# A change to a kernel

A Trainium2 kernel in Tile. Each change is traced through the code before it is run; then its result is given, and at the end why.

## The inputs

From the reference program:

~~~python
D_MODEL = 1024
BATCH = 1
SEQ = 2048
DEPTH = 1
D_MIX = D_MODEL
ATT_HEADS = 8
HEAD_DIM = 64
D_ATT = ATT_HEADS * HEAD_DIM
D_CONV = D_MIX - D_ATT
DILATED_PATTERNS = ((128, 1), (512, 4), (2048, 16))
ROPE_THETA = 500000.0
ROT_DIM = HEAD_DIM // 4
CONV_WIDTH = 31
N_MEM = 256
XATT_HEADS = 4
XATT_HEAD_DIM = D_MODEL // XATT_HEADS
D_FF = 4 * D_MODEL
D_IN = 3 * D_ATT + 2 * D_CONV
EPS = 1e-6
NEG_INF = -1e30
kernel_name = "hybrid_dilated_swa_conformer_encoder"
_drawn_inputs = setup_inputs
def setup_inputs(seed: int = 0) -> dict:
    key = jax.random.key(seed)
    ks = jax.random.split(key, 20)
    f32 = jnp.float32
    def w(k, shape, fan_in):
        return jax.random.normal(k, shape, f32) * (fan_in ** -0.5)
    def gain(k, shape):
        return 1.0 + 0.02 * jax.random.normal(k, shape, f32)
    return {
        "x": jax.random.normal(ks[0], (BATCH, SEQ, D_MODEL), f32),
        "mem": jax.random.normal(ks[1], (BATCH, N_MEM, D_MODEL), f32),
        "norm_mix_g": gain(ks[2], (DEPTH, D_MODEL)),
        "w_in": w(ks[3], (DEPTH, D_MODEL, D_IN), D_MODEL),
        "conv_w": w(ks[4], (DEPTH, CONV_WIDTH, D_CONV), CONV_WIDTH),
        "conv_b": 0.02 * jax.random.normal(ks[5], (DEPTH, D_CONV), f32),
        "conv_ln_g": gain(ks[6], (DEPTH, D_CONV)),
        "conv_ln_b": 0.02 * jax.random.normal(ks[7], (DEPTH, D_CONV), f32),
        "w_out": w(ks[8], (DEPTH, D_MIX, D_MODEL), D_MIX),
        "norm_x_g": gain(ks[9], (DEPTH, D_MODEL)),
        "norm_mem_g": gain(ks[10], (DEPTH, D_MODEL)),
        "w_xq": w(ks[11], (DEPTH, D_MODEL, D_MODEL), D_MODEL),
        "w_xk": w(ks[12], (DEPTH, D_MODEL, D_MODEL), D_MODEL),
        "w_xv": w(ks[13], (DEPTH, D_MODEL, D_MODEL), D_MODEL),
        "w_xo": w(ks[14], (DEPTH, D_MODEL, D_MODEL), D_MODEL),
        "norm_mlp_g": gain(ks[15], (DEPTH, D_MODEL)),
        "w_up": w(ks[16], (DEPTH, D_MODEL, D_FF), D_MODEL),
        "w_down": w(ks[17], (DEPTH, D_FF, D_MODEL), D_FF),
        "norm_final_g": gain(ks[18], (D_MODEL,)),
    }
def setup_inputs(seed=0):
    import zlib
    import numpy as np
    out = dict(_drawn_inputs(seed))
    spreads = {}
    factors = {'norm_mix_g': 5.658,
     'conv_b': 3.518,
     'conv_ln_g': 5.356,
     'conv_ln_b': 6.51,
     'norm_x_g': 8.0,
     'norm_mem_g': 8.0,
     'norm_mlp_g': 9.89,
     'norm_final_g': 8.463}
    for name, (base, spread) in spreads.items():
        noise = np.random.default_rng([zlib.crc32(name.encode()), seed]).standard_normal(out[name].shape)
        drawn = base * np.exp(spread * noise) if base else spread * noise
        out[name] = __import__('jax').numpy.asarray(drawn.astype(out[name].dtype))
    for name, factor in factors.items():
        out[name] = (out[name] * factor).astype(out[name].dtype)
    return out
~~~

## The kernel

This version passes the check below. Parts that the changes do not touch are left out, as marked.

~~~python
import math
from contextlib import ExitStack
from itertools import chain
import numpy as np
import concourse.bass as bass
from concourse import mybir
from concourse.masks import make_identity
F32 = mybir.dt.float32
F32R = mybir.dt.float32r
F16 = mybir.dt.float16
BF16 = mybir.dt.bfloat16
I32 = mybir.dt.int32
AF = mybir.ActivationFunctionType
ALU = mybir.AluOpType
AX = mybir.AxisListType
PSUM = bass.MemoryType.PSUM
DRAM = bass.MemoryType.DRAM
P = 128
S = 2048
D = 1024
H = 8
HD = 64
DATT = 512
DCONV = 512
CW = 31
NMEM = 256
XH = 4
DFF = 4096
EPS = 1e-6
BIG = 1e30
KC = D // P
NG = S // 512
PADI = 16
ROW = 66
VW = 130
VR = 8 * VW
GV = {"mix": 0, "x": 8, "mlp": 16, "final": 24, "conv_b": 32, "ln_g": 36, "ln_b": 40}
def f(ap):
    return ap.bitcast(F32)
def hybrid_layer(ctx, tc, A, out):
    nc = tc.nc
    ACT, DVE, POOL, PE = nc.scalar, nc.vector, nc.gpsimd, nc.tensor
    def pool(name, space=None, stack=ctx, side="left"):
        kw = {"reuse_waits": "tile", "side": side} if space is None else {"space": space}
        return stack.enter_context(tc.tile_pool(name=name, bufs=1, **kw))
    def dma(o, i):
        nc.sync.dma_start(o, i)
    dr = pool("dram", DRAM)
    cst = pool("cst")
    psp = pool("psp", PSUM)
    banks = {"mm": (0, 1, 2), "a": (3, 4), "b": (5, 6), "c": (7,), "S": (3, 4, 7), "T": (5, 6, 2), "O": (0, 1)}
    turn = dict.fromkeys(banks, 0)
    def ps(kind, name, shape=(P, 512), dtype=F32):
        bank = banks[kind][turn[kind] % len(banks[kind])]
        turn[kind] += 1
        return psp.tile(list(shape), dtype, tag=f"bank{bank}", name=name)
    krot = dr.tile([2, 2, H, 8, 2560], F32R, name="krot")
    krest = dr.tile([2, 384, 2560], F32R, name="krest")
    qrot = dr.tile([2, 2, H, 8, S], F32R, name="qrot")
    qrest = dr.tile([2, 384, S], F32R, name="qrest")
    vscr = dr.tile([16, 160, VR], F16, name="vscr")
    vscr1 = dr.tile([17, 16, 8, VR], F16, name="vscr1")
    uscr = [dr.tile([P, 2080], F32, name=f"uscr{c}") for c in range(4)]
    xscr = [dr.tile([P, S], F32, name=f"xscr{k}") for k in range(KC)]
    cscr = [dr.tile([P, S], F32, name=f"cscr{c}") for c in range(4)]
    oscr = [[dr.tile([S, 2 * ROW], F32, name=f"oscr{p}_{q}") for q in range(3)] for p in range(4)]
    cat = [dr.tile([P, S], F32, name=f"cat{k}") for k in range(KC)]
    ascr = [dr.tile([D, NMEM], F32, name=f"ascr{h}") for h in range(XH)]
    bscr = dr.tile([XH * NMEM, D], F32, name="bscr")
    hscr = [dr.tile([P, S], F32, name=f"hscr{k}") for k in range(KC)]
    ident = cst.tile([P, P], F32, name="ident")
    make_identity(nc, ident)
    ones = cst.tile([P, 4], F32, name="ones")
    DVE.memset(ones, 1.0)
    zero = cst.tile([P, 64], F32, name="zero")
    DVE.memset(zero, 0.0)
    mhalf = cst.tile([P, 1], F32, name="mhalf")
    DVE.memset(mhalf, -0.5)
    gv = cst.tile([P, 64], F32, name="gv")
    gm = cst.tile([P, 8], F32, name="gm")
    vinv = cst.tile([P, 4], F32, name="vinv")
    cw = cst.tile([P, 4, 32], F32, name="cw")
    lin = ExitStack()
    def setup0():
        mvec = t2("mvec", F32, (8, P))
        dma(mvec, A["norm_mem_g"][0].rearrange("(k p) -> k p", p=P))
        pm = ps("c", "pmvec")
        PE.transpose(pm[:, 0:8], mvec, ident[0:8, 0:8])
        ACT.copy(gm, pm[:, 0:8])
    def setup():
        vecs, cwn = t2("vecs", F32, (64, P)), t2("cwn", F32, (32, DCONV))
        DVE.memset(vecs, 0.0)
        DVE.memset(cwn, 0.0)
        for nm, key in (("norm_mix_g", "mix"), ("norm_x_g", "x"), ("norm_mlp_g", "mlp"),
                        ("conv_b", "conv_b"), ("conv_ln_g", "ln_g"), ("conv_ln_b", "ln_b")):
            v = A[nm][0].rearrange("(k p) -> k p", p=P)
            dma(vecs[GV[key]:GV[key] + v.shape[0], :], v)
        dma(vecs[GV["final"]:GV["final"] + 8, :], A["norm_final_g"].rearrange("(k p) -> k p", p=P))
        dma(cwn[0:CW, :], A["conv_w"][0])
        pv = ps("c", "pvec")
        PE.transpose(pv[:, 0:64], vecs, ident[0:64, 0:64])
        for c in range(4):
            PE.transpose(pv[:, 64 + 32 * c:96 + 32 * c], cwn[:, c * P:(c + 1) * P], ident[0:32, 0:32])
        ACT.copy(gv, pv[:, 0:64])
        ACT.copy(cw.rearrange("p a b -> p (a b)"), pv[:, 64:192])
    def gain(key, k):
        if key == "mem":
            return gm[:, k:k + 1]
        c = GV[key] + k
        return gv[:, c:c + 1]
    def rstd_col(dst, ss_ps, n, stat):
        v = stat.tile([P, 8], F32, tag="st_v", name="st_v", bufs=2)
        t = stat.tile([P, 8], F32, tag="st_t", name="st_t", bufs=2)
        DVE.tensor_scalar(v[:, :n], ss_ps, 1.0 / D, EPS, op0=ALU.mult, op1=ALU.add)
        newton_rsqrt(dst, v[:, :n], t[:, :n])
    def newton_rsqrt(dst, v, t):
        POOL.tensor_tensor(dst, v, mhalf.to_broadcast([P, v.shape[1]]), op=ALU.pow)
        DVE.tensor_tensor(t, dst, dst, op=ALU.mult)
        DVE.scalar_tensor_tensor(t, t, -0.5, v, op0=ALU.mult, op1=ALU.mult)
        DVE.scalar_tensor_tensor(dst, t, 1.5, dst, op0=ALU.add, op1=ALU.mult)
    def bcast_rows(dst_ps, col, n):
        for j in range(n):
            PE.transpose(dst_ps[:, j * P:(j + 1) * P], col[:, j:j + 1].to_broadcast([P, P]), ident)
    def wsplit(wp, src, name, bufs=2, shape=(P, 8, P), lo_eng=None):
        raw = wp.tile(list(shape), F32, tag="raw", name=f"raw_{name}", bufs=2)
        dma(raw, src) if not isinstance(src, list) else [dma(raw[s0], s1) for s0, s1 in src]
        return wsplit2(wp, raw, name, bufs, shape, lo_eng)
    def wsplit2(wp, raw, name, bufs=2, shape=(P, 8, P), lo_eng=None):
        hi = wp.tile(list(shape), F32R, tag="whi", name=f"whi_{name}", bufs=bufs)
        lo = wp.tile(list(shape), F32R, tag="wlo", name=f"wlo_{name}", bufs=bufs)
        ACT.copy(hi, raw)
        (lo_eng or DVE).tensor_tensor(lo, raw, f(hi), op=ALU.subtract)
        return hi, lo
    def wcols(w, c0, n=P, rows=None):
        v = w.rearrange("(k p) m -> p k m", p=P)
        return v[:, :, c0:c0 + n] if rows is None else v[:, rows[0]:rows[1], c0:c0 + n]
    def mm3(o, lh, ll, rh, rl, first, last):
        PE.matmul(o, lh, rh, start=first, stop=False)
        PE.matmul(o, lh, rl, start=False, stop=False)
        PE.matmul(o, ll, rh, start=False, stop=last)
    w_in, w_out = A["w_in"][0], A["w_out"][0]
    w_xq, w_xk, w_xv, w_xo = (A[n][0] for n in ("w_xq", "w_xk", "w_xv", "w_xo"))
    w_up, w_down = A["w_up"][0], A["w_down"][0]
    wp = pool("w_early", stack=lin)
    def conv_unit(c, n, alloc):
        u = alloc("u", (P, 542), f"cu{c}_{n}")
        dma(u, uscr[c][:, 512 * n:512 * n + 542])
        acc = alloc("acc", (P, 512), f"cacc{c}_{n}")
        DVE.tensor_scalar(acc, u[:, 0:512], cw[:, c, 0:1], gain("conv_b", c), op0=ALU.mult, op1=ALU.add)
        for t in range(1, CW):
            DVE.scalar_tensor_tensor(acc, u[:, t:t + 512], cw[:, c, t:t + 1], acc, op0=ALU.mult, op1=ALU.add)
        dma(cscr[c][:, 512 * n:512 * (n + 1)], acc)
    def conv_ln(n, alloc):
        sl = slice(512 * n, 512 * (n + 1))
        cs = []
        for c in range(4):
            t = alloc(f"cs{c}", F32, f"lc{n}_{c}")
            dma(t, cscr[c][:, sl])
            cs.append(t)
        sm = alloc("sum", F32, f"lsum{n}")
        q = alloc("q", F32, f"lq{n}")
        col = [alloc(f"col{i}", F32, f"lcol{n}{i}", (P, 4)) for i in range(3)]
        def colsum(key):
            pc = ps("c", f"lps{n}{key}")
            for j in range(4):
                PE.matmul(pc[:, j:j + 1], sm[:, j * P:(j + 1) * P], ones[:, 0:1], start=True, stop=True)
            return pc[:, 0:4]
        DVE.tensor_tensor(sm, cs[0], cs[1], op=ALU.add)
        DVE.tensor_tensor(sm, sm, cs[2], op=ALU.add)
        DVE.tensor_tensor(sm, sm, cs[3], op=ALU.add)
        DVE.tensor_scalar(col[0], colsum("m"), -1.0 / DCONV, None, op0=ALU.mult)
        rb = ps("c", f"lrb{n}")
        bcast_rows(rb, col[0], 4)
        for c in range(4):
            DVE.tensor_tensor(cs[c], cs[c], rb, op=ALU.add)
        ACT.activation(sm, cs[0], AF.Square)
        for c in range(1, 4):
            ACT.activation(q, cs[c], AF.Square)
            DVE.tensor_tensor(sm, sm, q, op=ALU.add)
        DVE.tensor_scalar(col[1], colsum("v"), 1.0 / DCONV, EPS, op0=ALU.mult, op1=ALU.add)
        newton_rsqrt(col[0], col[1], col[2])
        rb2 = ps("c", f"lrc{n}")
        bcast_rows(rb2, col[0], 4)
        for c in range(4):
            DVE.tensor_tensor(cs[c], cs[c], rb2, op=ALU.mult)
        for c in range(4):
            ACT.activation(cs[c], cs[c], AF.Silu, bias=gain("ln_b", c), scale=gain("ln_g", c))
        for c in range(4):
            dma(cat[4 + c][:, sl], cs[c])
    xna = [pool("x0", stack=lin)] + [pool(f"x{n}", stack=lin, side="right") for n in (1, 2, 3)]
    XH_ = {}
    XL_ = {}
    def xpool(part, i, n, name, shape=(P, 2, 512), dtype=F32R):
        return xna[n].tile(list(shape), dtype, tag=f"x{part}{i}_{n}", name=name)
    def xtiles(n):
        for i in range(KC // 2):
            for part, dst in (("h", XH_), ("l", XL_)):
                t = xpool(part, i, n, f"x{part}{i}_{n}")
                dst[2 * i, n], dst[2 * i + 1, n] = t[:, 0], t[:, 1]
    def load_nat(sp, src, name):
        t = [sp.tile([P, 512], F32, tag="nat", name=f"{name}_{e}", bufs=12) for e in range(2)]
        for e in range(2):
            dma(t[e], src[:, 512 * e:512 * e + 512])
        return t
    def nat_cols(t, k):
        return t[k // 4][:, (k % 4) * P:(k % 4 + 1) * P]
    def sumsq(sp, t, ss, j, n):
        for e in range(2):
            q = sp.tile([P, 512], BF16, tag="junk", name="junk", bufs=1)
            ACT.activation(q, t[e], AF.Square, accum_out=ss[:, n * e + j:n * e + j + 1])
    def rstd_nat(sp, nat, name):
        n = len(nat)
        ss = sp.tile([P, 8], F32, tag="ss", name=f"ss{name}", bufs=2)
        for j in range(n):
            sumsq(sp, nat[j], ss, j, n)
        r = sp.tile([P, 4], F32, tag="rs", name=f"rs{name}", bufs=2)
        DVE.tensor_tensor(ss[:, 0:n], ss[:, 0:n], ss[:, n:2 * n], op=ALU.add)
        rstd_col(r[:, 0:n], ss[:, 0:n], n, sp)
        return r
    def xprep(sp, n):
# ... lines 221 to 225 left out
        rbs = sp.tile([P, 512], F32, tag="rbs", name=f"rbs{n}", bufs=1)
        ACT.copy(rbs, rb)
        yield
        for k in range(KC):
# ... lines 230 to 232 left out
            xt = sp.tile([P, 512], F32, tag="xt", name=f"xts{n}_{k}", bufs=2)
            DVE.tensor_copy(xt, pt)
            dma(xscr[k][:, 512 * n:512 * (n + 1)], xt)
            xv = sp.tile([P, 512], F32, tag="xv", name=f"xv{n}_{k}", bufs=2)
# ... lines 237 to 241 left out
    def t2(name, dtype=F32, shape=(P, 512)):
        return lp.tile(list(shape), dtype, tag="t2", name=name, bufs=8)
    def memory(sp):
# ... lines 245 to 261 left out
        rbm = sp.tile([P, 2, NMEM], F32, tag="rbm", name="rbm")
# ... lines 263 to 266 left out
        def wtiles(name, shape=(P, 8, P)):
            i = cnt[0] % 4
            cnt[0] += 1
            if i < 2:
                return [wp.tile(list(shape), dt, tag=t, name=f"m{t}_{name}", bufs=2)
                        for t, dt in (("raw", F32), ("whi", F32R), ("wlo", F32R))]
            return [xpool(q, j, 2, f"m{q}{j}_{name}", shape, dt)
                    for q, j, dt in (("h", i - 2, F32), ("h", i, F32R), ("l", i, F32R))]
        def split(src, name, shape=(P, 8, P)):
            raw, hi, lo = wtiles(name, shape)
            dma(raw, src)
            ACT.copy(hi, raw)
            DVE.tensor_tensor(lo, raw, f(hi), op=ALU.subtract)
            return hi, lo
        def proj(w, name, th, tl):
            for j in range(KC):
                wh, wl = split(wcols(w, j * P), f"{name}{j}")
                pt = ps("mm", f"p{name}{j}")[:, 0:256]
                for k in range(KC):
                    mm3(pt, wh[:, k, :], wl[:, k, :], mh[k // 4][:, k % 4, :], ml[k // 4][:, k % 4, :],
                        k == 0, k == KC - 1)
                hv, lv = th[j // 4][:, j % 4, :], tl[j // 4][:, j % 4, :]
                ACT.copy(hv, pt)
                DVE.tensor_tensor(lv, pt, f(hv), op=ALU.subtract)
                yield
        def ttiles(name):
            return [[xpool(q, 2 + i, 3, f"t{q}{name}{i}", (P, 4, NMEM)) for i in range(2)] for q in "hl"]
# ... lines 294 to 312 left out
                pt = ps("mm", f"pa{h}{k2}")
# ... lines 314 to 333 left out
                    pt = ps("mm", f"pb{h}{mc}{nh}")
# ... lines 335 to 344 left out
    def run(gens, steps):
        live = list(zip(gens, steps))
        while live:
            for g in list(live):
                for _ in range(g[1]):
                    if next(g[0], live) is live:
                        live.remove(g)
                        break
# ... lines 353 to 362 left out
    def cp_tile(role, shape, name):
        return lb.tile(list(shape), F32, tag=role, name=name, bufs=2)
    def linear(wh, wl, n):
        pt = ps("mm", "lin")
        for k in range(KC):
            mm3(pt, wh[:, k, :], wl[:, k, :], XH_[k, n], XL_[k, n], k == 0, k == KC - 1)
        return pt
# ... lines 370 to 386 left out
    def vscale(w, pr):
        sq = [lb.tile([P, 4, P], F32, tag="vr", name=f"vsq{pr}{q}", bufs=2) for q in range(2)]
        for k in range(KC):
            ACT.activation(sq[k // 4][:, k % 4], w[:, k, :], AF.Square, scale=gain("mix", k))
        POOL.tensor_tensor(sq[0], sq[0], sq[1], op=ALU.add)
        POOL.tensor_tensor(sq[0][:, 0:2], sq[0][:, 0:2], sq[0][:, 2:4], op=ALU.add)
        pc = ps("c", f"vss{pr}")
# ... lines 394 to 403 left out
    def prep_v(g):
        raw = [wp.tile([P, 8, P], F32, tag="raw", name=f"raw_v{g}{e}", bufs=2) for e in range(2)]
        wh = lb.tile([P, 8, 256], F32R, tag="sth", name=f"wvh{g}")
        wl = lb.tile([P, 8, 256], F32R, tag="stl", name=f"wvl{g}")
        for e in range(2):
            dma(raw[e], wcols(w_in, 2 * DATT + 256 * g + P * e))
            vscale(raw[e], 2 * g + e)
            ACT.copy(wh[:, :, e * P:(e + 1) * P], raw[e])
            DVE.tensor_tensor(wl[:, :, e * P:(e + 1) * P], raw[e], f(wh[:, :, e * P:(e + 1) * P]), op=ALU.subtract)
        wv.append((wh, wl))
    def lin_v(g):
        wh, wl = wv[g]
        for t in range(16):
            n, j = divmod(t, 4)
            pt = ps("mm", f"v{g}_{t}")[:, 0:256]
# ... lines 419 to 421 left out
            st = lb.tile([P, 4, VW], F16, tag="vst", name=f"vst{g}_{t}", bufs=3)
# ... lines 423 to 431 left out
    def segs(c):
        o, p = [], 0
        while p < P:
            h, d = divmod(c * P + p, 48)
            m = min(48 - d, P - p)
            o.append((p, h, 16 + d, m))
            p += m
        return o
    def lin_qk(isq, c):
# ... lines 441 to 443 left out
        raw = wp.tile([P, 8, P], F32, tag="raw", name=f"raw_{nm}", bufs=2)
        if c == "r":
# ... lines 446 to 448 left out
            hi = wp.tile([P, 8, P], F32R, tag="whi", name=f"whi_{nm}", bufs=2)
            lo = wp.tile([P, 8, P], F32R, tag="wlo", name=f"wlo_{nm}", bufs=2)
# ... lines 451 to 461 left out
        def store(hl, t, cols):
            if c == "r":
                d = rot[hl].rearrange("x h j s -> (x h j) s")
            else:
                d = rest[hl, c * P:(c + 1) * P]
            dma(f(d[:, cols]), f(t))
        if not isq:
            sth = lb.tile([P, 16, 160], F32R, tag="sth", name=f"sth_{nm}")
            stl = lb.tile([P, 16, 160], F32R, tag="stl", name=f"stl_{nm}")
# ... lines 471 to 506 left out
    zrow = lb.tile([16, 1, VR], F16, tag="sth", name="zrow")
# ... lines 508 to 516 left out
    def ln_lin(role, dtype, name, shape=(P, 512)):
        if role[:3] == "col":
            return lp.tile(list(shape), F32, tag="cl_" + role, name=name)
        if role[:2] == "cs":
            return cp_tile("u" if role[2] < "2" else "acc", shape, name)
        return lb.tile(list(shape), dtype, tag="vr", name=name, bufs=2)
    def conv_half0(c):
        for n in range(2):
            conv_unit(c, n, cp_tile)
# ... lines 526 to 534 left out
    conv_half0(3)
    lin_qk(False, "r")
    lin_qk(True, "r")
    lin_qk(False, 0)
    conv_ln(0, ln_lin)
    lin_qk(True, 0)
    lin_qk(False, 1)
    conv_ln(1, ln_lin)
    lin_qk(False, 2)
    lin_qk(True, 1)
    lin_qk(True, 2)
    lin.close()
    att, tail = ExitStack(), ExitStack()
    wk_ = pool("att_work", stack=att)
    hq_ = pool("att_first_q", stack=att)
    he1 = pool("att_head1", stack=att)
    v1_ = pool("att_v1", stack=att)
    v3_ = pool("att_v3", stack=att)
    hf_ = pool("att_first", stack=att)
    pool("att_pad", stack=att).tile([P, 136], F32, name="pad")
    he_ = [pool("att_head0", stack=att), he1]
    v2_ = pool("att_v2", stack=att)
    op_ = pool("att_o", stack=tail, side="right")
    ap_ = pool("att_comb", stack=tail, side="right")
    mask = hq_.tile([P, 6 * 256 + P], F32, name="mask")
    dma(mask, A["masks"])
    def load_head(h):
        hp_ = hf_ if h in (0, 6) else he_[h % 2]
        k = hp_.tile([P, 16, 160], F32R, tag="ks", name=f"ks{h}")
        qh = hp_.tile([P, S], F32R, tag="qh", name=f"qh{h}")
        ql = (hq_ if hp_ is hf_ else hp_).tile([P, S], F32R, tag="ql", name=f"ql{h}")
        def rows(dst, rot, rest, z, x):
            dma(f(dst[64 * x:64 * x + 16]), f(rot[z, :, h]))
            dma(f(dst[64 * x + 16:64 * x + 64]), f(rest[z, 48 * h:48 * h + 48]))
# ... lines 569 to 574 left out
    def load_v(pr, pat):
        es = slice(pr * 2 * VW, (pr + 1) * 2 * VW)
        if pat == 0:
            v = v1_.tile([P, 17, 2 * VW], F16, tag="v1", name=f"v1_{pr}")
            dma(v, vscr1[:, :, :, es].rearrange("c r i e -> (r i) c e"))
        elif pat == 1:
            v = v2_.tile([P, 4, 5, 2 * VW], F16, tag="v2", name=f"v2_{pr}")
# ... lines 582 to 584 left out
        else:
            v = v3_.tile([P, 16, 2 * VW], F16, tag="v3", name=f"v3_{pr}")
            dma(v, vscr[:, PADI:PADI + P, es].rearrange("r i e -> i r e"))
        return v
    def att_group(pat, g, hh, K, V, ost, opt):
        k, qh, ql = K
# ... lines 591 to 593 left out
        sm = wk_.tile([P, 2, 256], F32, tag="sm", name="sm", bufs=4)
        pe = wk_.tile([P, 2, 256], F32, tag="pe", name="pe", bufs=4)
# ... lines 596 to 619 left out
        pt = ps("T", "pt", (P, 2 * nch, P))
# ... lines 621 to 623 left out
        ph = wk_.tile([P, 4, P], F16, tag="ph", name="ph", bufs=4)
        pl = wk_.tile([P, 4, P], F16, tag="pl", name="pl", bufs=4)
        ACT.copy(ph[:, 0:2 * nch], pt)
        DVE.tensor_tensor(pl[:, 0:2 * nch], pt, ph[:, 0:2 * nch], op=ALU.subtract)
        for z in range(2):
            blk = 2 * g + z
            o = opt[:, blk % 4]
            for c in range(nch):
# ... lines 632 to 638 left out
                vv = vv[:, hh * VW:(hh + 1) * VW]
                th_, tl_ = ph[:, nch * z + c, :], pl[:, nch * z + c, :]
                PE.matmul(o, th_, vv[:, 0:HD + 1], start=(c == 0), stop=False)
                PE.matmul(o[:, 0:HD], th_, vv[:, HD + 2:VW], start=False, stop=False)
                last["pe"] = PE.matmul(o, tl_, vv[:, 0:HD + 1], start=False, stop=(c == nch - 1))
    def after(stack, *names):
        for nm in names:
            if nm in last:
                stack.enter_context(tc.issue_after(last[nm].ins))
    def combine(pr, hf, stage, c, dst=None):
        late = pr == 3 and hf
        W = DVE if late else POOL
        o0 = osts[pr, 0][:, 8 * hf:8 * hf + 8]
        if stage == 0:
            ld = op_.tile([P, 2, 8, 2, ROW], F32, tag="ost0", name="cld_l", bufs=2) if late else \
                ap_.tile([P, 2, 8, 2, ROW], F32, tag="cld", name=f"cld{pr}_{hf}")
            for pat in (1, 2):
                dma(ld[:, pat - 1].rearrange("p j h e -> p j (h e)"),
                    oscr[pr][pat][1024 * hf:1024 * (hf + 1)].rearrange("(j p) e -> p j e", p=P))
            c["ld"] = ld
        elif stage == 1:
            ld = c["ld"]
            c["sm"] = sm_ = ap_.tile([P, 5, 16], F32, tag="csm", name=f"csm{pr}_{hf}")
            c["e3"] = e3 = ap_.tile([P, 3, 8, 2], F32, tag="ce", name=f"ce{pr}_{hf}")
            mm_ = sm_[:, 0].rearrange("p (j h) -> p j h", h=2)
            with ExitStack() as st:
                if not late:
                    after(st, "dve")
                DVE.tensor_tensor(mm_, ld[:, 0, :, :, HD + 1], ld[:, 1, :, :, HD + 1], op=ALU.min)
                DVE.tensor_tensor(mm_, mm_, o0[:, :, :, HD + 1], op=ALU.min)
            W.tensor_tensor(e3[:, 0], mm_, o0[:, :, :, HD + 1], op=ALU.subtract)
            for pat in (1, 2):
                W.tensor_tensor(e3[:, pat], mm_, ld[:, pat - 1, :, :, HD + 1], op=ALU.subtract)
        elif stage == 2:
            ld, sm_, e3 = c["ld"], c["sm"], c["e3"]
            c["at"] = at = ap_.tile([P, 8, 2, HD], F32, tag="cat", name=f"cat{pr}_{hf}")
            with ExitStack() as st:
                if not late:
                    after(st, "dve", "act")
                ACT.activation(e3, e3, AF.Exp)
                d3 = sm_[:, 1:4].rearrange("p q (j h) -> p q j h", h=2)
                W.tensor_tensor(d3[:, 0], e3[:, 0], o0[:, :, :, HD], op=ALU.mult)
                for pat in (1, 2):
                    W.tensor_tensor(d3[:, pat], e3[:, pat], ld[:, pat - 1, :, :, HD], op=ALU.mult)
                dn = sm_[:, 4]
                W.tensor_tensor(dn, sm_[:, 1], sm_[:, 2], op=ALU.add)
                W.tensor_tensor(dn, dn, sm_[:, 3], op=ALU.add)
                DVE.reciprocal(dn, dn)
                d2 = dn.rearrange("p (j h) -> p j h", h=2)
                for pat in range(3):
                    i, o = (o0[:, :, :, 0:HD], at) if pat == 0 else (ld[:, pat - 1, :, :, 0:HD],) * 2
                    W.tensor_tensor(e3[:, pat], e3[:, pat], d2, op=ALU.mult)
                    W.tensor_tensor(o, i, e3[:, pat].unsqueeze(3).to_broadcast([P, 8, 2, HD]), op=ALU.mult)
                for pat in (1, 2):
                    W.tensor_tensor(at, at, ld[:, pat - 1, :, :, 0:HD], op=ALU.add)
        else:
            at = c["at"]
            n = 2 * hf + stage - 3
            with ExitStack() as st:
                if pr < 3:
                    after(st, "pe", "act", "dve")
                pt = ps("O" if pr < 3 else "a", f"catT{pr}_{n}")
                for j in range(4):
                    PE.transpose(pt[:, j * P:(j + 1) * P], at[:, 4 * (n % 2) + j].rearrange("p h d -> p (h d)"), ident)
                sl = slice(512 * n, 512 * (n + 1))
                if dst:
                    vs = vinv[:, pr:pr + 1]
                    ACT.activation(dst[0][:, sl], pt, AF.Copy, scale=vs)
                    DVE.scalar_tensor_tensor(dst[1][:, sl], pt, vs, f(dst[0][:, sl]), op0=ALU.mult, op1=ALU.subtract)
                else:
                    ct = ap_.tile([P, 512], F32, tag="ct", name=f"ct{pr}_{n}", bufs=2)
                    DVE.tensor_scalar(ct, pt, vinv[:, pr:pr + 1], None, op0=ALU.mult)
                    dma(cat[pr][:, sl], ct)
    last = {}
    cnt_ = [0]
    todo = {}
    osts = {}
    def store_o(pr, pat):
        os_ = oscr[pr][pat]
        src = osts[pr, pat].rearrange("p b h e -> p b (h e)")
        if pat == 1:
            ov = os_.rearrange("(s p b) e -> b p s e", p=P, b=4)
            for b in range(4):
                dma(ov[b], src[:, 4 * b:4 * b + 4])
        else:
            dma(os_.rearrange("(p r) e -> p r e", r=16), src)
    vt = [None] * 3
    nxt = load_head(0)
    for pat in (2, 1, 0):
        vt[pat] = load_v(0, pat)
    unit = 0
    def att_unit(pr, hh, pat, hb, K):
        ost = osts[pr, pat]
        opt = ps("O", "opt", (P, 4, HD + 1))
        for g in range(2 * hb, 2 * hb + 2):
            att_group(pat, g, hh, K, vt[pat], ost, opt)
        if pat != 2:
            ACT.copy(ost[:, 4 * hb:4 * hb + 4, hh, 0:HD + 1], opt)
        else:
            DVE.tensor_copy(ost[:, 4 * hb:4 * hb + 4, hh, 0:HD + 1], opt)
    for pr in range(H // 2):
# ... lines 740 to 749 left out
        for pat in (2, 1, 0):
            osts[pr, pat] = op_.tile([P, 16, 2, ROW], F32, tag=f"ost{pat}", name=f"ost{pr}_{pat}",
# ... lines 752 to 755 left out
        K = [nxt, load_head(2 * pr + 1)]
        for i, (hh, pat, hb) in enumerate(order):
# ... lines 758 to 766 left out
            for a in todo.pop(unit, []):
                combine(*a)
    att.close()
    zp = pool("post_z")
    pp = pool("post")
    xa = pool("post_x0")
    pool("post_pad").tile([P, 240], F32, name="pad")
    wq = pool("w_post")
    xc, xb = pool("post_x5"), pool("post_x4")
    late_pools = {}
    def wpost(src, name):
        return wsplit(wq, src, name, bufs=3)
    def tmp(name, bufs=4, dtype=F32, shape=(P, 512)):
        return pp.tile(list(shape), dtype, tag="tmp", name=name, bufs=bufs)
    def big(letter, k, name, dtype=F32R, shape=(P, 1024)):
        pl = {"z": zp, "y": late_pools.get("y"), "x": (xa, xa, xa, xa, xb, xc, xc, xc)[k]}[letter[0]]
        return pl.tile(list(shape), dtype, tag=f"{letter}{k}", name=name)
    def add_sq(hsl, ssum, first):
        if first:
            ACT.activation(ssum, hsl, AF.Square)
        else:
            q = tmp("sq")
            ACT.activation(q, hsl, AF.Square)
            DVE.tensor_tensor(ssum, ssum, q, op=ALU.add)
    def ssum_tile(n):
        return pp.tile([P, 512], F32, tag="ssum", name=f"ssum{n}", bufs=2)
    def rstd_from(ssum):
        pc = ps("c", "nps")
        for j in range(4):
            PE.matmul(pc[:, j:j + 1], ssum[:, j * P:(j + 1) * P], ones[:, 0:1], start=True, stop=True)
        r = pp.tile([P, 8], F32, tag="nr", name="nr", bufs=2)
        rstd_col(r[:, 0:4], pc[:, 0:4], 4, pp)
        return r
    def resid_linear(w, rhs_h, rhs_l, resid, t0, hs, ssums, korder, name, key, yh, yl, before_last=None):
        def part(pt, n, wt, ks):
            wh, wl = wt
            sl = slice(512 * n, 512 * (n + 1))
            for k in ks:
                mm3(pt, wh[:, k, :], wl[:, k, :], rhs_h[k][:, sl], rhs_l[k][:, sl], k == korder[0], k == korder[-1])
        def finish(pt, m, n):
            sl = slice(512 * n, 512 * (n + 1))
            x = tmp("res")
            dma(x, resid[m][:, t0 + 512 * n:t0 + 512 * (n + 1)])
            h = hs[m][:, sl]
            DVE.tensor_tensor(h, pt, x, op=ALU.add)
            ACT.activation(yh[m][:, sl], h, AF.Copy, scale=gain(key, m))
            DVE.scalar_tensor_tensor(yl[m][:, sl], h, gain(key, m), f(yh[m][:, sl]), op0=ALU.mult, op1=ALU.subtract)
            add_sq(h, ssums[n], m == 0)
        for ms in ((0, 1, 2), (3, 4, 5), (6, 7)):
            wt = [wpost(wcols(w, m * P), f"{name}{m}") for m in ms]
            for n in range(2):
                steps = (korder[0:4], korder[4:7], korder[7:8]) if ms[0] == 0 and n == 0 else (korder,)
                pts = {}
                for ks in steps:
                    if before_last and len(steps) > 1 and ks is steps[-1]:
                        before_last()
                    for m, x in zip(ms, wt):
                        if m not in pts:
                            pts[m] = ps("mm", f"{name}{m}_{n}")
                        part(pts[m], n, x, ks)
                        if ks is steps[-1]:
                            finish(pts[m], m, n)
    def ln_post(role, dtype, name, shape=(P, 512)):
        if role[:3] == "col":
            return pp.tile(list(shape), dtype, tag="ln_" + role, name=name)
        tag = {"cs0": "xl6", "cs1": "xh6", "cs2": "xl7", "cs3": "xh7", "sum": "xh4", "q": "xl4", "hi": "xh5",
               "lo": "xl5"}[role]
        return (xb if tag[2] == "4" else xc).tile(list(shape), dtype, tag=tag, name=name)
    def half(hf):
        t0 = 1024 * hf
        ch = {}
        cl = {}
        korder = [4, 5, 6, 7, 0, 1, 2, 3] if hf else [5, 6, 7, 4, 0, 1, 2, 3]
        for k in korder:
            ch[k] = big("xh", k, f"ch{hf}_{k}")
            cl[k] = big("xl", k, f"cl{hf}_{k}")
            if k == 3 and hf == 0:
                continue
            dma(f(cl[k]), cat[k][:, t0:t0 + 1024])
            for n in range(2):
                sl = slice(512 * n, 512 * n + 512)
                ACT.copy(ch[k][:, sl], f(cl[k][:, sl]))
                DVE.tensor_tensor(cl[k][:, sl], f(cl[k][:, sl]), f(ch[k][:, sl]), op=ALU.subtract)
        hs = [big("z", m, f"h{hf}_{m}", F32) for m in range(KC)]
        ssums = [ssum_tile(n) for n in range(2)]
        yh, yl = [], []
        def before_last():
            if hf == 0:
                for n in range(NG):
                    combine(H // 2 - 1, n // 2, 3 + n % 2, cs[n // 2], None if n > 1 else (ch[3], cl[3]))
                tail.close()
                late_pools["y"] = pool("post_y")
            for k in range(KC):
                yh.append(big("yh", k, f"yh{hf}_{k}"))
                yl.append(big("yl", k, f"yl{hf}_{k}"))
        resid_linear(w_out, ch, cl, xscr, t0, hs, ssums, korder, f"o{hf}_", "x", yh, yl, before_last)
        rs = [rstd_from(ssums[n]) for n in range(2)]
        for r in rs:
            DVE.tensor_scalar(r[:, 4:8], r[:, 0:4], -1.0, None, op0=ALU.mult)
        for m in range(KC):
            dma(hscr[m][:, t0:t0 + 1024], hs[m])
        pth, ptl = [], []
        for h in range(XH):
            a = []
            for q in range(2):
                if h == 0:
                    ah, al = (wq.tile([P, 4, 256], F32R, tag=t, name=f"{t}a{hf}{q}", bufs=3) for t in ("whi", "wlo"))
# ... lines 874 to 880 left out
                raw = wq.tile([P, 4, 256], F32, tag="raw", name=f"rawa{h}{q}", bufs=2)
# ... lines 882 to 888 left out
            for n in range(2):
                pb = [ps("b", f"ptx{mc}") for mc in range(2)]
                for t2_ in range(2):
                    sp_ = ps("a", "xs")
                    mx = pp.tile([P, 2], F32, tag="xmx", name="xmx", bufs=3)
                    dn = pp.tile([P, 2], F32, tag="xdn", name="xdn", bufs=3)
# ... lines 895 to 904 left out
                    for z in range(2):
                        rc = 4 + 2 * t2_ + z
                        ACT.activation(pe[:, 256 * z:256 * z + 256], sp_[:, 256 * z:256 * z + 256], AF.Exp,
                                       bias=mx[:, z:z + 1], scale=rs[n][:, rc:rc + 1], accum_out=dn[:, z:z + 1])
                    DVE.reciprocal(dn, dn)
                    for z in range(2):
                        DVE.tensor_scalar(pe[:, 256 * z:256 * z + 256], pe[:, 256 * z:256 * z + 256],
                                          dn[:, z:z + 1], None, op0=ALU.mult)
                    for z in range(2):
                        for mc in range(2):
                            c0 = P * (2 * t2_ + z)
                            PE.transpose(pb[mc][:, c0:c0 + P], pe[:, 256 * z + P * mc:256 * z + P * mc + P], ident)
                sl = slice(512 * n, 512 * (n + 1))
                for mc in range(2):
                    ACT.copy(pth[2 * h + mc][:, sl], pb[mc])
                    DVE.tensor_tensor(ptl[2 * h + mc][:, sl], pb[mc], f(pth[2 * h + mc][:, sl]), op=ALU.subtract)
        hs = [big("z", m, f"g{hf}_{m}", F32) for m in range(KC)]
        ssums = [ssum_tile(n) for n in range(2)]
        yh = [big("yh", k, f"mh{hf}_{k}") for k in range(KC)]
        yl = [big("yl", k, f"ml{hf}_{k}") for k in range(KC)]
        resid_linear(bscr, pth, ptl, hscr, t0, hs, ssums, list(range(KC)), f"x{hf}_", "mlp", yh, yl)
        rsb = ssums
        for n in range(2):
            r = rstd_from(ssums[n])
            rb = ps("c", "nrb")
            bcast_rows(rb, r, 4)
            ACT.copy(rsb[n], rb)
        fin = []
        def final(n):
            if n == 0:
                fin.extend(big("yl" if k > 3 else "yh", 4 + k % 4, f"fin{hf}_{k}", F32) for k in range(KC))
            r = rstd_from(ssums[n])
            sl = slice(512 * n, 512 * (n + 1))
            for k in range(KC):
                DVE.tensor_scalar(fin[k][:, sl], hs[k][:, sl], gain("final", k), None, op0=ALU.mult)
            for j in range(4):
                c0 = 512 * n + P * j
                ot = big(("yh", "yl")[j % 2], 2 * n + j // 2 if hf else 3, f"ot{hf}{n}{j}", F32)
                for g in range(2):
                    pt = ps("ab"[g], "ot")
                    for i in range(4):
                        PE.transpose(pt[:, P * i:P * i + P], fin[4 * g + i][:, c0:c0 + P], ident)
                    if g:
                        ACT.activation(ot[:, 512:1024], pt, AF.Copy, scale=r[:, j:j + 1])
                    else:
                        DVE.tensor_scalar(ot[:, 0:512], pt, r[:, j:j + 1], None, op0=ALU.mult)
                dma(out[0, t0 + c0:t0 + c0 + P, :], ot)
        FG = 8
        mark = {}
        for fg in range(FG):
            hh_ = [big("xh", c, f"hh{hf}_{fg}_{c}") for c in range(4)]
            hl_ = [big("xl", c, f"hl{hf}_{fg}_{c}") for c in range(4)]
            for c2 in range(2):
                wt = [wpost(wcols(w_up, fg * 512 + (2 * c2 + e) * P), f"u{fg}_{c2}{e}") for e in range(2)]
                for n in range(2):
                    sl = slice(512 * n, 512 * (n + 1))
                    for e in range(2):
                        c = 2 * c2 + e
                        wh, wl = wt[e]
                        pt = ps("mm", "up")
                        for k in range(KC):
                            mm3(pt, wh[:, k, :], wl[:, k, :], yh[k][:, sl], yl[k][:, sl], k == 0, k == KC - 1)
                        r = tmp("rl")
                        DVE.scalar_tensor_tensor(r, pt, 0.0, rsb[n], op0=ALU.max, op1=ALU.mult)
                        ACT.activation(r, r, AF.Square)
                        ACT.copy(hh_[c][:, sl], r)
                        mark[fg] = DVE.tensor_tensor(hl_[c][:, sl], r, f(hh_[c][:, sl]), op=ALU.subtract)
            if hf == 0 and 1 <= fg <= 4:
                with tc.issue_after(mark[fg].ins):
                    for n in range(2, 4):
                        conv_unit(fg - 1, n, lambda role, shape, name, n=n: (xc if n % 2 else xb).tile(
                            list(shape), F32, tag=("xh" if role == "u" else "xl") + str(4 + n % 2), name=name))
            if hf == 0 and 5 <= fg <= 6:
                conv_ln(fg - 3, ln_post)
            last = fg == FG - 1
            if last:
                ssums = [ssum_tile(n) for n in range(2)]
            def down(mp2, n, wh, wl):
                sl = slice(512 * n, 512 * (n + 1))
                for e in range(2):
                    m = 2 * mp2 + e
                    es = slice(P * e, P * e + P)
                    pt = ps("mm", "dn")
                    for k in range(4):
                        mm3(pt, wh[:, k, es], wl[:, k, es], hh_[k][:, sl], hl_[k][:, sl], k == 0, k == 3)
                    DVE.tensor_tensor(hs[m][:, sl], hs[m][:, sl], pt, op=ALU.add)
                    if last:
                        add_sq(hs[m][:, sl], ssums[n], m == 0)
            keep = []
            for mp2 in range(4):
                raw = wq.tile([P, 4, 256], F32, tag="raw", name=f"rawd{fg}_{mp2}", bufs=2)
                dma(raw, wcols(w_down, mp2 * 256, 256, (4 * fg, 4 * fg + 4)))
                if last and hf == 1:
                    wh = big("xh", 4 + mp2, f"dh{mp2}", F32R, (P, 4, 256))
                    wl = big("xl", 4 + mp2, f"dl{mp2}", F32R, (P, 4, 256))
                    ACT.copy(wh, raw)
                    DVE.tensor_tensor(wl, raw, f(wh), op=ALU.subtract)
                    keep.append((wh, wl))
                else:
                    wh, wl = wsplit2(wq, raw, f"d{fg}_{mp2}", 3, (P, 4, 256))
                    for n in range(2):
                        down(mp2, n, wh, wl)
            if keep:
                for n in range(2):
                    for mp2 in range(4):
                        down(mp2, n, *keep[mp2])
                    final(n)
        if hf == 0:
            for n in range(2):
                final(n)
    for hf in range(2):
        half(hf)
def _constants():
    q = np.arange(P)[:, None]
    big = np.float32(BIG)
    def m01(valid):
        return np.where(valid, np.float32(0), big).astype(np.float32)
    c, r, i = np.meshgrid(np.arange(2), np.arange(16), np.arange(8), indexing="ij")
    t1 = (128 * c - 64 + 16 * i + r).reshape(-1)[None, :]
    c, a, i = np.meshgrid(np.arange(2), np.arange(4), np.arange(32), indexing="ij")
    t2 = (4 * (32 * c - 16 + i) + a).reshape(-1)[None, :]
    out = []
    for t in (t1, t2):
        band = np.abs(t - q) <= 64
        out += [m01(band & (t >= 0)), m01(band), m01(band & (t < P))]
    out.append(m01(np.abs(np.arange(P)[None, :] - q) <= 64))
    masks = np.concatenate(out, axis=1)
    freqs = np.float32(500000.0) ** (-np.arange(0, 16, 2, dtype=np.float32) / np.float32(16))
    ang = np.arange(S, dtype=np.float32)[:, None] * freqs.astype(np.float32)[None, :]
    cos, sin = np.cos(ang).T, np.sin(ang).T
    j = np.arange(P) % 8
    sg = np.where(np.arange(P) < 64, -1.0, 1.0).astype(np.float32)[:, None]
    rope = np.stack([cos[j], sg * sin[j]]).astype(np.float32)
    return {"masks": np.ascontiguousarray(masks), "rope": np.ascontiguousarray(rope)}
_INS = ['x', 'mem', 'norm_mix_g', 'w_in', 'conv_w', 'conv_b', 'conv_ln_g', 'conv_ln_b', 'w_out', 'norm_x_g',
        'norm_mem_g', 'w_xq', 'w_xk', 'w_xv', 'w_xo', 'norm_mlp_g', 'w_up', 'w_down', 'norm_final_g']
_OUTS = [((1, 2048, 1024), 'float32')]
def kernel(**inputs):
# ... lines 1043 to 1051 left out
    for name, a in src.items():
        a = _np.ascontiguousarray(a)
        arrays[f"in_{name}_dram"] = a
        args[name] = nc.dram_tensor(f"in_{name}_dram", a.shape, _mybir.dt.from_np(a.dtype), kind="ExternalInput").ap()
    outs = []
    for i, (shape, dtype) in enumerate(_OUTS):
        dt = _mybir.dt.from_np(_np.dtype(dtype))
        outs.append(nc.dram_tensor(f"out_{i}_dram", shape, dt, kind="ExternalOutput").ap())
# ... lines 1060 to 1065 left out
~~~

## The check

Each version is built for the chip and then run in the instruction-level simulator with its race detector on. The run must end, and the outputs must be finite and agree with the reference within bounds. A version can fail by a data race, a semaphore race, a deadlock, NaN or inf, wrong values, a read of memory that it has not written, or a refusal by the build. The simulator fills memory that was never written with NaN and refuses most reads of bytes that still belong to an earlier tile. Tile gives a tile its slot at its first write; tiles of one tag take their slots in the order in which the code first writes them, while other ready work may be reordered; a deadlock over slots is found when the kernel is built.

## Change 1, to the kernel above

~~~diff
--- before.py
+++ after.py
@@ -65,6 +65,8 @@
     cscr = [dr.tile([P, S], F32, name=f"cscr{c}") for c in range(4)]
     oscr = [[dr.tile([S, 2 * ROW], F32, name=f"oscr{p}_{q}") for q in range(3)] for p in range(4)]
     cat = [dr.tile([P, S], F32, name=f"cat{k}") for k in range(KC)]
+    convh = [dr.tile([P, 1024], F32R, name=f"convh{c}") for c in range(4)]
+    convl = [dr.tile([P, 1024], F32R, name=f"convl{c}") for c in range(4)]
     ascr = [dr.tile([D, NMEM], F32, name=f"ascr{h}") for h in range(XH)]
     bscr = dr.tile([XH * NMEM, D], F32, name="bscr")
     hscr = [dr.tile([P, S], F32, name=f"hscr{k}") for k in range(KC)]
@@ -72,6 +74,8 @@
     make_identity(nc, ident)
     ones = cst.tile([P, 4], F32, name="ones")
     DVE.memset(ones, 1.0)
+    ones_r = cst.tile([P, 4], F32R, name="ones_r")
+    ACT.copy(ones_r, ones)
     zero = cst.tile([P, 64], F32, name="zero")
     DVE.memset(zero, 0.0)
     mhalf = cst.tile([P, 1], F32, name="mhalf")
@@ -118,6 +122,11 @@
         DVE.tensor_tensor(t, dst, dst, op=ALU.mult)
         DVE.scalar_tensor_tensor(t, t, -0.5, v, op0=ALU.mult, op1=ALU.mult)
         DVE.scalar_tensor_tensor(dst, t, 1.5, dst, op0=ALU.add, op1=ALU.mult)
+    def colsum(pc, hi, lo):
+        for j in range(4):
+            js = slice(j * P, (j + 1) * P)
+            PE.matmul(pc[:, j:j + 1], hi[:, js], ones_r[:, 0:1], start=True, stop=False)
+            PE.matmul(pc[:, j:j + 1], lo[:, js], ones_r[:, 0:1], start=False, stop=True)
     def bcast_rows(dst_ps, col, n):
         for j in range(n):
             PE.transpose(dst_ps[:, j * P:(j + 1) * P], col[:, j:j + 1].to_broadcast([P, P]), ident)
@@ -160,15 +169,17 @@
         sm = alloc("sum", F32, f"lsum{n}")
         q = alloc("q", F32, f"lq{n}")
         col = [alloc(f"col{i}", F32, f"lcol{n}{i}", (P, 4)) for i in range(3)]
-        def colsum(key):
+        def sums(key):
+            hi, lo = alloc("hi", F32R, f"lsh{n}{key}"), alloc("lo", F32R, f"lsl{n}{key}")
+            ACT.copy(hi, sm)
+            POOL.tensor_tensor(lo, sm, f(hi), op=ALU.subtract)
             pc = ps("c", f"lps{n}{key}")
-            for j in range(4):
-                PE.matmul(pc[:, j:j + 1], sm[:, j * P:(j + 1) * P], ones[:, 0:1], start=True, stop=True)
+            colsum(pc, hi, lo)
             return pc[:, 0:4]
         DVE.tensor_tensor(sm, cs[0], cs[1], op=ALU.add)
         DVE.tensor_tensor(sm, sm, cs[2], op=ALU.add)
         DVE.tensor_tensor(sm, sm, cs[3], op=ALU.add)
-        DVE.tensor_scalar(col[0], colsum("m"), -1.0 / DCONV, None, op0=ALU.mult)
+        DVE.tensor_scalar(col[0], sums("m"), -1.0 / DCONV, None, op0=ALU.mult)
         rb = ps("c", f"lrb{n}")
         bcast_rows(rb, col[0], 4)
         for c in range(4):
@@ -177,7 +188,7 @@
         for c in range(1, 4):
             ACT.activation(q, cs[c], AF.Square)
             DVE.tensor_tensor(sm, sm, q, op=ALU.add)
-        DVE.tensor_scalar(col[1], colsum("v"), 1.0 / DCONV, EPS, op0=ALU.mult, op1=ALU.add)
+        DVE.tensor_scalar(col[1], sums("v"), 1.0 / DCONV, EPS, op0=ALU.mult, op1=ALU.add)
         newton_rsqrt(col[0], col[1], col[2])
         rb2 = ps("c", f"lrc{n}")
         bcast_rows(rb2, col[0], 4)
@@ -186,7 +197,15 @@
         for c in range(4):
             ACT.activation(cs[c], cs[c], AF.Silu, bias=gain("ln_b", c), scale=gain("ln_g", c))
         for c in range(4):
-            dma(cat[4 + c][:, sl], cs[c])
+            if n > 1:
+                dma(cat[4 + c][:, sl], cs[c])
+                continue
+            th_ = alloc("hi", F32R, f"lh{n}_{c}")
+            tl_ = alloc("lo", F32R, f"ll{n}_{c}")
+            ACT.copy(th_, cs[c])
+            POOL.tensor_tensor(tl_, cs[c], f(th_), op=ALU.subtract)
+            dma(f(convh[c][:, sl]), f(th_))
+            dma(f(convl[c][:, sl]), f(tl_))
     xna = [pool("x0", stack=lin)] + [pool(f"x{n}", stack=lin, side="right") for n in (1, 2, 3)]
     XH_ = {}
     XL_ = {}
@@ -553,6 +572,7 @@
     hf_ = pool("att_first", stack=att)
     pool("att_pad", stack=att).tile([P, 136], F32, name="pad")
     he_ = [pool("att_head0", stack=att), he1]
+    pool("att_pad2", stack=att).tile([P, 3600], F32, name="pad2")
     v2_ = pool("att_v2", stack=att)
     op_ = pool("att_o", stack=tail, side="right")
     ap_ = pool("att_comb", stack=tail, side="right")
@@ -648,6 +668,7 @@
     def combine(pr, hf, stage, c, dst=None):
         late = pr == 3 and hf
         W = DVE if late else POOL
+        X = DVE if pr == 3 else POOL
         o0 = osts[pr, 0][:, 8 * hf:8 * hf + 8]
         if stage == 0:
             ld = op_.tile([P, 2, 8, 2, ROW], F32, tag="ost0", name="cld_l", bufs=2) if late else \
@@ -688,9 +709,9 @@
                 for pat in range(3):
                     i, o = (o0[:, :, :, 0:HD], at) if pat == 0 else (ld[:, pat - 1, :, :, 0:HD],) * 2
                     W.tensor_tensor(e3[:, pat], e3[:, pat], d2, op=ALU.mult)
-                    W.tensor_tensor(o, i, e3[:, pat].unsqueeze(3).to_broadcast([P, 8, 2, HD]), op=ALU.mult)
+                    (X if pat == 1 else W).tensor_tensor(o, i, e3[:, pat].unsqueeze(3).to_broadcast([P, 8, 2, HD]), op=ALU.mult)
                 for pat in (1, 2):
-                    W.tensor_tensor(at, at, ld[:, pat - 1, :, :, 0:HD], op=ALU.add)
+                    X.tensor_tensor(at, at, ld[:, pat - 1, :, :, 0:HD], op=ALU.add)
         else:
             at = c["at"]
             n = 2 * hf + stage - 3
@@ -790,10 +811,16 @@
             DVE.tensor_tensor(ssum, ssum, q, op=ALU.add)
     def ssum_tile(n):
         return pp.tile([P, 512], F32, tag="ssum", name=f"ssum{n}", bufs=2)
-    def rstd_from(ssum):
+    def rstd_from(ssum, last=False):
         pc = ps("c", "nps")
-        for j in range(4):
-            PE.matmul(pc[:, j:j + 1], ssum[:, j * P:(j + 1) * P], ones[:, 0:1], start=True, stop=True)
+        if last:
+            for j in range(4):
+                PE.matmul(pc[:, j:j + 1], ssum[:, j * P:(j + 1) * P], ones[:, 0:1], start=True, stop=True)
+        else:
+            hi, lo = tmp("sh", dtype=F32R), tmp("sl", dtype=F32R)
+            ACT.copy(hi, ssum)
+            DVE.tensor_tensor(lo, ssum, f(hi), op=ALU.subtract)
+            colsum(pc, hi, lo)
         r = pp.tile([P, 8], F32, tag="nr", name="nr", bufs=2)
         rstd_col(r[:, 0:4], pc[:, 0:4], 4, pp)
         return r
@@ -841,6 +868,10 @@
             ch[k] = big("xh", k, f"ch{hf}_{k}")
             cl[k] = big("xl", k, f"cl{hf}_{k}")
             if k == 3 and hf == 0:
+                continue
+            if k > 3 and hf == 0:
+                dma(f(ch[k]), f(convh[k - 4]))
+                dma(f(cl[k]), f(convl[k - 4]))
                 continue
             dma(f(cl[k]), cat[k][:, t0:t0 + 1024])
             for n in range(2):
@@ -933,7 +964,7 @@
         def final(n):
             if n == 0:
                 fin.extend(big("yl" if k > 3 else "yh", 4 + k % 4, f"fin{hf}_{k}", F32) for k in range(KC))
-            r = rstd_from(ssums[n])
+            r = rstd_from(ssums[n], hf == 1 and n == 1)
             sl = slice(512 * n, 512 * (n + 1))
             for k in range(KC):
                 DVE.tensor_scalar(fin[k][:, sl], hs[k][:, sl], gain("final", k), None, op0=ALU.mult)
~~~

### Trace

1. Hunks in order.
 - New DRAM tiles convh[c], convl[c], [128,1024] F32R, c = 0..3.
 - New SBUF constant ones_r [P,4] F32R in cst, written by ACT.
 - New outer `colsum(pc, hi, lo)`: eight fp32r matmuls, two per PSUM column, moving operand one column wide.
 - In conv_ln, `sums(key)` replaces the local colsum: it allocates roles "hi" and "lo", with ACT and POOL writes.
 - End of conv_ln: for n < 2, split and store to convh/convl; for n > 1, store to cat as before.
 - att_pad2, 3600 fp32 = 14400 bytes per partition, between att_head0 and att_v2.
 - combine: X picks DVE for pr == 3, for one multiply and the final adds.
 - rstd_from: a split path using tag "tmp", and the old fp32 path when last.
 - half: hf 0 with k > 3 loads convh/convl directly.
 - final passes `hf == 1 and n == 1`.

2. ones_r. `ACT.copy(ones_r, ones)` comes after `DVE.memset(ones, 1.0)`, and a tracked dependency joins them. 1.0 is exact in any reduced format. The tile costs a few bytes. Every matmul reading it comes later in the code. Nothing is wrong here.

3. colsum on PE. Per j: hi with start=True, stop=False, then lo with start=False, stop=True, both into column j. Does the start of column j+1 damage column j? It clears bits over the bank, but column j's group is already complete, and data is not cleared. The lo matmul finds its own bit set and adds. The groups never interleave, so the sums are right. The output is 128 partitions by one fp32 column. Whether fp32r allows a moving width of 1 the Trainium skill does not say; this stays an open risk and not a finding.

4. `sums` during the first phase. The calls are `conv_ln(0, ln_lin)` and `conv_ln(1, ln_lin)`. Which tags do the roles reach in ln_lin?
 - "col0..2" go to `tag="cl_" + role`.
 - "cs0","cs1" go to "u" and "cs2","cs3" to "acc", two slots each, so four tiles fit.
 - "sum", "q", "hi", "lo" all fall to `return lb.tile(list(shape), dtype, tag="vr", name=name, bufs=2)`.
 So four roles share two slots of 2048 bytes. Before the change, of these roles only sum and q used them, which fits exactly.

5. The first writes of tag "vr" in conv_ln(0), by hand:
 - `DVE.tensor_tensor(sm, cs[0], cs[1], op=ALU.add)`: sm takes the first slot once earlier users such as vscale's vsq tiles have gone.
 - In sums("m"), `ACT.copy(hi, sm)`: hi takes the second slot.
 - `POOL.tensor_tensor(lo, sm, f(hi), op=ALU.subtract)`: lo needs a third slot.
 q has not been written, so it holds nothing at this point. Can sm or hi be released first?

6. Release of hi. It is read by the very instruction that first writes lo, and by `PE.matmul(pc[:, j:j + 1], hi[:, js], ones_r[:, 0:1], ...)`. A release depends on all accessors, and the lo subtraction is one of them. So hi's slot cannot be freed before lo is written.

7. Release of sm. The same subtraction reads sm. After it come `ACT.activation(sm, cs[0], AF.Square)`, the adds of q, and sums("v"), which copies sm again. The Square also needs cs[0] after the mean is added, hence rb, col[0] and pc, hence the lo matmuls. So sm's slot is freed only long after lo.

8. Can anything break this? It would take a third slot or another tag for "hi"/"lo" in the first phase. ln_lin is printed whole and the diff has no hunk in it. vscale also uses "vr" with `bufs=2`. The definition of lb is left out, but the bufs value is given at the call. Reordering of other work cannot free either slot, since both remaining releases depend on the blocked instruction itself. lo waits for a slot of sm or hi, and both wait for lo: a cycle, met when the kernel is built.

9. The tail loop of conv_ln for n = 0 (th_, tl_ in "vr") would on its own have two slots once sm and q are dead, rotating per c. It is never reached in scheduling.

10. ln_post for n = 2, 3: "sum" is xh4, "q" xl4, "hi" xh5, "lo" xl5, all separate tags. In sums("v") the hi tile waits for sums("m")'s hi, whose last reader is an earlier matmul. This closes; the fault is confined to ln_lin.

11. DRAM hand-over. convh[c][:, sl] for n = 0, 1 covers columns 0..1023, and half 0 reads exactly 1024. cat[4+c] columns 0..1023 are now unwritten; half 1 reads t0 = 1024 onward, written by n = 2, 3. No unwritten read follows.

12. rstd_from split: sh and sl are two of four "tmp" slots, and earlier tmp tiles (res, sq and rl among them) end without needing them. `final`'s argument selects the fp32 path once. Fine.

13. combine with X. The pat 1 multiply and the adds on DVE have SBUF operands with tracked dependencies across POOL and DVE. The values do not change.

14. att_pad2 adds 14400 bytes. The total needs the bufs of ost tiles, which are left out, so the sum cannot be formed.

15. Weighing. The certain fault on every schedule is the "vr" slot cycle at the first `lo` in conv_ln(0). Space under att_pad2 and the one-column fp32r matmul are only possible refusals. The forecast is that the build finds a deadlock over tile slots.

Verdict before the run: it deadlocks (chance of passing: 4 in 100).

### Result

The version deadlocked.

~~~text
DeadlockException: Deadlock detected!
Tile lc1_0_5207 (needed by I-5208, InstDMACopy from kernel.py::47) is waiting for a slot of tag 'u' of pool 'lin_b' (bufs=2); all of that tag's slots are held by lc0_0_4849, lc0_1_4851.
Tile lc1_2_5211 (needed by I-5212, InstDMACopy from kernel.py::47) is waiting for a slot of tag 'acc' of pool 'lin_b' (bufs=2); all of that tag's slots are held by lc0_2_4853, lc0_3_4855.
Tile lsl0m_4866 (needed by I-4868, InstTensorTensor from kernel.py::175) is waiting for a slot of tag 'vr' of pool 'lin_b' (bufs=2); all of that tag's slots are held by lsh0m_4865, lsum0_4857.
Tile ql6_9667 (needed by I-9676, InstDMACopy from kernel.py::47) is waiting for a slot of tag 'ql' of pool 'att_first_q' (bufs=1); all of that tag's slots are held by ql0_5746.
Tile v2_1_7006 (needed by I-7007, InstDMACopy from kernel.py::47) is waiting for a slot of tag 'v2' of pool 'att_v2' (bufs=1); all of that tag's slots are held by v2_0_5759.
If the tiles on a line above must be live at the same time, raise bufs= for their tag or give some of them another tag.
  line 1091, in kernel: with _tile.TileContext(nc, schedule_with_timeline_sim=True) as tc, ExitStack() as ctx:
~~~

## Trying a fix

Steps 5 to 7 found it: `lsl0m_4866` waits at line 175, the `lo` subtraction, for a `vr` slot of `lin_b` (bufs=2), held by `lsh0m_4865` and `lsum0_4857`, which that subtraction reads. A repair supplies slots outside `vr`; `sth` and `stl` already exist in `lb`.

~~~diff
--- before.py
+++ after.py
@@ -539,4 +539,6 @@
         if role[:2] == "cs":
             return cp_tile("u" if role[2] < "2" else "acc", shape, name)
+        if role in ("hi", "lo"):
+            return lb.tile(list(shape), dtype, tag={"hi": "sth", "lo": "stl"}[role], name=name)
         return lb.tile(list(shape), dtype, tag="vr", name=name, bufs=2)
     def conv_half0(c):
~~~

`vr` again serves only `sum` and `q`. Each `hi` and `lo` takes the single slot of its own tag, whose earlier tile needs only earlier instructions to end. The 2048 bytes fit in slots of 10240, so no space is added. The risk is a `sth` tile kept across calls by left-out lines, which is unlikely, or a second fault that the deadlock hid: the one-column fp32r matmul. Chance of passing: 77 in 100.

The patched version was refused by the build.

~~~text
DOES NOT COMPILE: (Matmult: I-4870)Source Kernel "kernel:"File "kernel.py",line 128 [INTERNAL_ERROR] [NCC_IXCG864] ISA check failed
 6# 0x00005563896FF59B in bin/walrus_driver
[cut]
~~~

### A second try, on top of the first

The first try's cause was right: the slot deadlock is gone, and a fault that it hid shows. The build refuses Matmult I-4870, line 128, with "ISA check failed"; the rest is cut and states no rule. Line 128 is in the new `colsum`: its fp32r matmul takes `ones_r[:, 0:1]` and writes `pc[:, j:j + 1]`, one column. The old column sum used that width with fp32 operands and built; the printed `mm3` calls use fp32r 256 or 512 wide. One column is thus the likely offence, in the `lo` matmul too. The repair needs a wider aligned output: four columns of `ones_r` fill four equal PSUM columns per j, and both readers take every fourth column. Mending `colsum` serves `sums` and `rstd_from` and keeps the split.

~~~diff
--- before.py
+++ after.py
@@ -126,6 +126,7 @@
         for j in range(4):
             js = slice(j * P, (j + 1) * P)
-            PE.matmul(pc[:, j:j + 1], hi[:, js], ones_r[:, 0:1], start=True, stop=False)
-            PE.matmul(pc[:, j:j + 1], lo[:, js], ones_r[:, 0:1], start=False, stop=True)
+            PE.matmul(pc[:, 4 * j:4 * j + 4], hi[:, js], ones_r[:, 0:4], start=True, stop=False)
+            PE.matmul(pc[:, 4 * j:4 * j + 4], lo[:, js], ones_r[:, 0:4], start=False, stop=True)
+        return pc[:, 0:16].rearrange("p (j t) -> p j t", t=4)[:, :, 0]
     def bcast_rows(dst_ps, col, n):
         for j in range(n):
@@ -175,6 +176,5 @@
             POOL.tensor_tensor(lo, sm, f(hi), op=ALU.subtract)
             pc = ps("c", f"lps{n}{key}")
-            colsum(pc, hi, lo)
-            return pc[:, 0:4]
+            return colsum(pc, hi, lo)
         DVE.tensor_tensor(sm, cs[0], cs[1], op=ALU.add)
         DVE.tensor_tensor(sm, sm, cs[2], op=ALU.add)
@@ -816,4 +816,5 @@
     def rstd_from(ssum, last=False):
         pc = ps("c", "nps")
+        tot = pc[:, 0:4]
         if last:
             for j in range(4):
@@ -823,7 +824,7 @@
             ACT.copy(hi, ssum)
             DVE.tensor_tensor(lo, ssum, f(hi), op=ALU.subtract)
-            colsum(pc, hi, lo)
+            tot = colsum(pc, hi, lo)
         r = pp.tile([P, 8], F32, tag="nr", name="nr", bufs=2)
-        rstd_col(r[:, 0:4], pc[:, 0:4], 4, pp)
+        rstd_col(r[:, 0:4], tot, 4, pp)
         return r
     def resid_linear(w, rhs_h, rhs_l, resid, t0, hs, ssums, korder, name, key, yh, yl, before_last=None):
~~~

The width is now four, starting on a multiple of four, and 16 of the 512 columns are used. Each `start` clears the bits of groups already complete, so every sum stays, and the strided view has the shape [128, 4] that its readers expect. The message names no rule, so a refusal for another reason remains possible, as does a later fault. The slots and the space are unchanged, and the old build reached code generation, which favours a pass. Chance of passing: 85 in 100.

The patched version passed the check.

The run confirms both cures together; the first patch never passed alone, and the patched version was not run on a chip. The patch cures both faults and keeps the split sums. It gives up the one-column output, and successive `hi` tiles share one slot, as do the `lo` tiles. "`vr` again serves only `sum` and `q`" is false: `vscale` takes `tag="vr"` too. That no `sth` tile outlives its call was a wrong guess: the printed `prep_v` puts one in `wv`, and `lin_v` takes it in a later call.

## Why change 1 failed

For the slots, the rule comes from the check: a tile takes its slot at its first write. A release depends on all accessors, so an instruction cannot free the tiles it reads for its own output. The old kernel was protected because its layer norm asked `vr` for `sum` and `q` alone.

The second rule comes from the build: it refuses the one-column matmul with both operands in `F32R` and accepts the same product four columns wide on a multiple of four. The tile and instruction numbers of the deadlock message place I-4870 at the first `hi` matmul, `j` = 0, directly after the `lo` subtraction I-4868 and the tile `pc`. It starts at column 0, as the accepted one does, so the width decides there. What the narrowest legal width is, and whether a four-column output may start elsewhere, the runs do not show. The old column sums had fp32 operands, which protected them at one column. Widening loses no value: a later `start` clears bits of the bank, not data, and every group before it is complete. The four columns of a group are equal, so one of them is enough for the reader.

On a chip. The build stops while the instructions are being ordered, so no program exists and nothing reaches a chip.

The trace in hindsight. The forecast of the deadlock was right. Steps 4 to 7 decided it and hold.

Step 3 left the one-column fp32r matmul as "an open risk and not a finding". It was a second fault: the build refused it as soon as the deadlock was gone. Its reasoning about the bits and the sums holds, and the four-column form relies on the same reasoning. Step 15 counted this matmul among refusals that were only possible; one of the two was real.

The space sum of step 14 could not be formed, but the patched version keeps `att_pad2` and passed, so the space suffices. The `tmp` use of step 12, the hand-over of step 11 and the choice of engine in step 13 also stand in the patched version and passed the check with it. Step 9 speaks of `th_` and `tl_` in `vr`; the patched version gives them other tags, so that claim was not tested.

To carry over. When a change adds temporaries through a role-to-tag helper, resolve each new role in every helper passed in, and count the tiles live at each first write against that tag's bufs. When it also changes a matmul's dtype, treat a width that no passing matmul of that dtype uses as a possible second fault, which a deadlock can hide.
